# A change to a kernel

A Trainium2 kernel in raw Bass. Each change is traced through the code before it is run; then its result is given, and at the end why.

## The inputs

From the reference program:

~~~python
D_MODEL = 1024
BATCH = 1
SEQ = 256
DEPTH = 2
CTX_LEN = 256
GRID_W = 64
N_BRANCH = 4
BRANCH_W = D_MODEL // N_BRANCH
HEAD_DIM = 64
GDN_HEADS = BRANCH_W // HEAD_DIM
GDN_CHUNK = 64
CONV_K = 5
RET_HEADS = BRANCH_W // HEAD_DIM
RET_CHUNK = 128
GQA_HEADS = BRANCH_W // HEAD_DIM
GQA_KV_HEADS = 2
Q_BLOCK = 128
FNET_GROUPS = 4
FNET_GROUP_DIM = BRANCH_W // FNET_GROUPS
ROPE_THETA = 10000.0
ROPE_FREQS = HEAD_DIM // 4
D_FF = 2816
N_EXPERTS = 8
TOP_K = 2
N_DENSE = (DEPTH + 1) // 2
N_MOE = DEPTH // 2
EPS = 1e-6
A_QKV = 3 * BRANCH_W
A_Z = BRANCH_W
A_AB = 4 * GDN_HEADS
B_W = 4 * BRANCH_W
C_Q = GQA_HEADS * HEAD_DIM
C_KV = 2 * GQA_KV_HEADS * HEAD_DIM
D_W = FNET_GROUPS * FNET_GROUP_DIM
OFF_B = A_QKV + A_Z + A_AB
OFF_C = OFF_B + B_W
OFF_D = OFF_C + C_Q + C_KV
P_IN = OFF_D + D_W
kernel_name = "hybrid_dit_prefix_block"
_drawn_inputs = setup_inputs
def setup_inputs(seed: int = 0) -> dict:
    key = jax.random.key(seed)
    ks = jax.random.split(key, 28)
    f32 = jnp.float32
    D = D_MODEL
    def nrm(k, shape, scale):
        return jax.random.normal(k, shape, f32) * scale
    dt = jnp.exp(jax.random.uniform(ks[10], (DEPTH, 2, GDN_HEADS), f32, math.log(1e-3), math.log(1e-1)))
    ret_base = np.log(-np.log1p(-(2.0 ** (-5.0 - np.arange(RET_HEADS)))))
    return {
        "x": nrm(ks[0], (BATCH, SEQ, D), 1.0),
        "c": nrm(ks[1], (BATCH, D), 1.0),
        "ctx": nrm(ks[2], (BATCH, CTX_LEN, D), 1.0),
        "c_ctx": nrm(ks[3], (D,), 1.0),
        "ada_w": nrm(ks[4], (DEPTH, D, 6 * D), 0.5 * D ** -0.5),
        "ada_b": nrm(ks[5], (DEPTH, 6 * D), 0.02),
        "norm_g": 1.0 + nrm(ks[6], (DEPTH, 4, D), 0.05),
        "w_in": nrm(ks[7], (DEPTH, D, P_IN), D ** -0.5),
        "conv_w": nrm(ks[8], (DEPTH, CONV_K, A_QKV), CONV_K ** -0.5),
        "gdn_a_log": jnp.log(jax.random.uniform(ks[9], (DEPTH, 2, GDN_HEADS), f32, 1.0, 16.0)),
        "gdn_dt_bias": dt + jnp.log(-jnp.expm1(-dt)),
        "gdn_norm_g": 1.0 + nrm(ks[11], (DEPTH, HEAD_DIM), 0.05),
        "ret_log_decay_raw": jnp.asarray(ret_base, dtype=f32) + nrm(ks[12], (DEPTH, 2, RET_HEADS), 0.1),
        "ret_norm_g": 1.0 + nrm(ks[13], (DEPTH, BRANCH_W), 0.05),
        "qk_norm_g": 1.0 + nrm(ks[14], (DEPTH, 2, HEAD_DIM), 0.05),
        "w_branch": nrm(ks[15], (DEPTH, N_BRANCH, BRANCH_W, D), BRANCH_W ** -0.5),
        "w_gate": nrm(ks[16], (DEPTH, N_BRANCH, D, D), D ** -0.5),
        "b_gate": nrm(ks[17], (DEPTH, N_BRANCH, D), 0.02),
        "w_out": nrm(ks[18], (DEPTH, D, D), D ** -0.5),
        "ffn_w1": nrm(ks[19], (N_DENSE, D, D_FF), D ** -0.5),
        "ffn_w3": nrm(ks[20], (N_DENSE, D, D_FF), D ** -0.5),
        "ffn_w2": nrm(ks[21], (N_DENSE, D_FF, D), D_FF ** -0.5),
        "moe_router": nrm(ks[22], (N_MOE, D, N_EXPERTS), D ** -0.5),
        "moe_w1": nrm(ks[23], (N_MOE, N_EXPERTS, D, D_FF), D ** -0.5),
        "moe_w3": nrm(ks[24], (N_MOE, N_EXPERTS, D, D_FF), D ** -0.5),
        "moe_w2": nrm(ks[25], (N_MOE, N_EXPERTS, D_FF, D), D_FF ** -0.5),
    }
def setup_inputs(seed=0):
    import zlib
    import numpy as np
    out = dict(_drawn_inputs(seed))
    spreads = {}
    factors = {'gdn_norm_g': 2.739, 'ret_norm_g': 3.147, 'qk_norm_g': 6.115, 'b_gate': 5.327}
    for name, (base, spread) in spreads.items():
        noise = np.random.default_rng([zlib.crc32(name.encode()), seed]).standard_normal(out[name].shape)
        drawn = base * np.exp(spread * noise) if base else spread * noise
        out[name] = __import__('jax').numpy.asarray(drawn.astype(out[name].dtype))
    for name, factor in factors.items():
        out[name] = (out[name] * factor).astype(out[name].dtype)
    return out
~~~

## The kernel

This version passes the check below. Parts that the changes do not touch are left out, as marked.

~~~python
from collections import namedtuple
from contextlib import ExitStack
import concourse.bass as bass
from concourse import mybir
F32 = mybir.dt.float32
F32R = mybir.dt.float32r
F16 = mybir.dt.float16
I32 = mybir.dt.int32
ACT = mybir.ActivationFunctionType
ALU = mybir.AluOpType
AX = mybir.AxisListType.X
P = 128
D = 1024
KD = D // P
SEQ = 256
TOK = 2 * SEQ
NT = TOK // P
DEPTH = 2
BW = 256
HD = 64
# ... lines 21 to 23 left out
NF = D_FF // P
# ... lines 25 to 27 left out
MW = 32
# ... lines 29 to 52 left out
A_YT = A_FT + 2 * TOK
A_TR = A_YT + 4 * 2 * TOK
A_END = A_TR + 7168
A_GS = KD * TOK
A_HI = NF * TOK
V_BG, V_CONV = 0, 32
# ... lines 59 to 65 stand in the diff
    "x_hi": 8, "x_lo": 8, "w_hi": 22, "w_lo": 22, "w_used": 14, "ab_mm": 1, "ab_cp": 1,
    "pad_ok": 1, "win_mm": 23, "win_ok": 23, "conv_ok": 1, "silu_ok": 6, "ab_x": 1, "prm_e": 1, "ab_e": 1, "ab_ok": 1,
# ... lines 68 to 71 left out
    "gd_ng": 2, "gd_D": 4, "gd_E": 4, "gd_Eb": 4, "gd_Em": 1, "gd_kk": 2, "gd_M": 4, "gd_Xp": 2, "gd_Xv": 2, "gd_xt": 4, "gd_XT": 4,
    "gd_A": 4, "gd_R": 1, "gd_q": 2, "gd_k": 1, "qt_mm": 4, "qt_ok": 4,
    "lv_mm1": 10, "lv_T1": 20, "lv_mm2": 10, "lv_XT": 20, "lv_tp": 20, "lv_X": 20, "u_mm": 4, "u_ok": 4, "w_mm": 2, "w_ok": 2,
    "st_w": 14, "st_v": 14, "st_s": 14, "st_S": 14, "st_o": 16, "st_oc": 8, "st_oa": 8,
# ... lines 76 to 83 stand in the diff
    def __init__(self, semaphore, base):
        self.semaphore, self.base, self.raised = semaphore, base, 0
# ... lines 86 to 92 left out
def build_program(nc, d, out):
    with ExitStack() as ctx:
# ... lines 95 to 98 left out
        bank = [ctx.enter_context(nc.psum_tensor(f"bank{i}", [P, 512], F32)) for i in range(8)]
# ... lines 100 to 102 left out
        uT = sb("uT", [P, KD, TOK])
# ... lines 104 to 106 left out
        shift = sb("shift", [P, DEPTH, 2, KD, 2])
        scl = sb("scl", [P, DEPTH, 2, KD, 2])
        gpost = sb("gpost", [P, DEPTH, 2, KD, 2])
        stat = sb("stat", [P, 2, 4 * NT])
# ... lines 111 to 129 left out
        def area(at, *shape):
            n = 1
            for x in shape:
                n *= x
            v = arena[:, at:at + n]
            names = "abcd"[:len(shape)]
            if len(shape) == 1:
                return v
            return v.rearrange(f"p ({' '.join(names)}) -> p {' '.join(names)}",
                               **{names[i]: shape[i] for i in range(1, len(shape))})
# ... lines 140 to 153 left out
        GB = area(A_YT, 2, D)
# ... lines 155 to 158 left out
        qtil = area(A_TR + 4096, 2, NT, BW)
# ... lines 160 to 165 stand in the diff
        arena_at, u_at = nc.lookup_mloc(arena).addr, nc.lookup_mloc(uT).addr
# ... lines 167 to 169 left out
        GB_END = A_YT + 2 * D
        dsp = parts("dsp", arena_at + 4 * GB_END, 3 * D, 3, D)
        x_hi = [nc.alloc_sbuf_tensor_at(f"x_hi{q}", [P, n, TOK], F32R, offset=arena_at + 4 * at)
                for q, (n, at) in enumerate(((6, A_HI), (2, GB_END + 6 * D)))]
        x_lo = nc.alloc_sbuf_tensor_at("x_lo", [P, KD, TOK], F32R, offset=u_at)
# ... lines 175 to 181 stand in the diff
        win_hi = [nc.alloc_sbuf_tensor_at(f"win_hi{i}", [P, D], F32R, offset=arena_at + 4 * at)
                  for i, at in enumerate((A_YT + D, A_YT + 2 * D, A_YT, A_TR + D))]
        h_keep = nc.dram_tensor("h_keep", (P, 2, D), F32, kind="Internal").ap()
        abT = area(A_TR, TOK)
        sil0 = area(GB_END + 7 * D, 2, TOK)
# ... lines 187 to 210 left out
        hid = area(0, NF, TOK)
# ... lines 212 to 221 left out
        sig = [Signals(*[signal(name, l) for name in SIGNALS]) for l in range(DEPTH)]
# ... lines 223 to 235 left out
            def link(ins):
                n[0] += 1
                ins.then_inc(s, 1)
                eng.wait_ge(s, n[0])
# ... lines 240 to 319 left out
        PARTS = ([[0, 1], [2, 3]], [[2], [3]])
        def part_banks(l, g):
            return 2 * len(PARTS[l][g]) * g
        def part_rows(l, g, b):
            n = len(PARTS[l][g])
            return [(4 // n * b + q, slice(P * n * q, P * n * (q + 1))) for q in range(4 // n)]
        def part_columns(l, g):
            return slice(P * PARTS[l][g][0], P * (PARTS[l][g][-1] + 1))
        block = ctx.enter_context(nc.Block())
        @block.sync
        def _(sp):
# ... lines 331 to 337 left out
            for n, (src, shape) in enumerate(slots):
                if n in GATES:
                    sp.wait_ge(*sig[GATES.index(n)].w_mm(2))
                if n - 4 in GATES:
                    sp.wait_ge(*sig[GATES.index(n - 4)].st_o(8 if n - 4 == GATES[1] else 16))
# ... lines 343 to 347 left out
                if n == WIN_SLOT[1][0] + RING - 1:
                    sp.wait_ge(*sig[0].po_h2(NT))
# ... lines 350 to 364 left out
            for t in range(2):
                sp.wait_ge(*sig[1].po_h2(t + 1))
# ... lines 367 to 369 left out
        def _(pe):
            W = Weights(pe)
            def transpose(dst, src):
                return pe.transpose(dst, src, ident)
            def prenorm_T(g_xs, g_tp, g_ok, tiles):
                pe.wait_ge(*g_xs(len(tiles)))
                for k in range(KD):
                    if k >= 4:
                        pe.wait_ge(*g_ok[k % 2](k // 2 - 1))
# ... lines 379 to 384 stand in the diff
                    pe.matmul(bank[first + n][:, :], ones, diag[:, n], start=True, stop=True).then_inc(g_m.up, 1)
            def dense_experts_pe(s):
                with pe.Fori(0, NE // 2) as i:
                    for e in range(2):
                        at = PER * e
                        for c in range(NF // 2):
# ... lines 391 to 396 left out
                            for m in range(2):
                                f = 2 * c + m
                                pe.wait_ge(*s.f_hid(2 * NF * i + (NF * e + f - 1) + 2))
# ... lines 400 to 404 left out
                                mm.then_inc(s.f_mm.up, 1)
                            pe.wait_ge(*s.f_mm(2 * NF * i + (NF * e + 2 * c + 2)))
                            pe.sem_inc(slot_free, 2)
                        pe.wait_ge(*s.f_hid(2 * NF * i + (NF * (e + 1) + 2)))
                        pe.wait_ge(*s.f_acc(2 * i + (e + 1)))
# ... lines 410 to 424 left out
                        pe.sem_inc(s.f_out.up, 1)
            def sparse_experts_pe(s):
# ... lines 427 to 464 left out
                for e in range(NE):
# ... lines 466 to 485 left out
                    for f in range(NF):
# ... lines 487 to 490 left out
                        if f == 0:
                            pe.wait_ge(*a.f_acc(e + 1))
# ... lines 493 to 527 left out
            for l in range(DEPTH):
                s = sig[l]
                ctx_out = l < DEPTH - 1
# ... lines 531 to 537 stand in the diff
                    low = ring_lo[:, n % RING, :]
                    if c0 == OFF_AB:
# ... lines 540 to 542 left out
                        for p, u in enumerate((u_hi, x_lo)):
# ... lines 544 to 550 left out
                        pe.wait_ge(*s.ab_mm(1))
                    else:
# ... lines 553 to 560 stand in the diff
                            w = [win_hi[win_buffer(q)], low[:, D * half:D * (half + 1)]]
                            if c0 < OFF_Z or c0 == OFF_F:
                                for m in range(2):
                                    for k in range(4 * half, 4 * half + 4):
# ... lines 565 to 567 left out
                                        for p, (x, u) in enumerate(((0, u_hi), (0, x_lo), (1, u_hi))):
# ... lines 569 to 999 left out
                pe.wait_ge(*s.po_mm(len(tiles)))
# ... lines 1001 to 1004 left out
                else:
                    pe.wait_ge(*s.po_h1(1))
                gate_rows(s.gb_d2, s.gb_m2, 0 if ctx_out else 4, streams)
                if not ctx_out:
                    pe.wait_ge(*s.v_even(1))
                    pe.wait_ge(*s.v_odd(1))
                    pe.wait_ge(*s.po_h1(2))
# ... lines 1012 to 1019 left out
                if ctx_out:
                    pe.wait_ge(*s.gb_ok2(4))
                if ctx_out:
                    for q in range(2 * NF):
                        c, j, half = q // 4, q // 2 % 2, q % 2
                        pe.wait_ge(*g_wlo(MW + q + 1))
                        if c == 0:
                            pe.wait_ge(*g_xlo(KD + 4 * half + 4))
                        if c >= 2 and q % 4 == 0:
                            pe.wait_ge(*s.f_hid(2 * c - 2))
                        for k in range(4 * half, 4 * half + 4):
                            for m in range(2):
                                n = CW * (k % 4) + P * m
                                for i, (w, x) in enumerate(((0, x_high(k)), (0, x_lo[:, k, :]), (1, x_high(k)))):
                                    mm = pe.matmul(bank[4 * (c % 2) + 2 * j + m][:, :], dsp[w][:, q % 3, n:n + P], x,
# ... lines 1035 to 1057 stand in the diff
                    router_logits(1).then_inc(s.rlog.up, 1)
                    pe.wait_ge(*s.gb_ok2(2))
                    for k in range(KD):
                        for t in range(2):
                            mm = transpose(bank[2 + 2 * t + k // 4][:, P * (k % 4):P * (k % 4 + 1)],
                                           uT[:, k, SEQ + P * t:SEQ + P * (t + 1)])
                    mm.then_inc(moe.m_st.up, 1)
                    pe.wait_ge(*s.rcomb(3))
# ... lines 1066 to 1069 left out
                    rows_of(bank[0][:, 0:NE], ones, ones).then_inc(s.rlog.up, 1)
                    pe.matmul(bank[1][:, 0:NE], tri, msk[:, 0, :], start=True, stop=True)
                    rows_of(bank[1][:, NE:2 * NE], ones, tri).then_inc(s.rlog.up, 1)
                    pe.wait_ge(*s.rcomb(4))
# ... lines 1074 to 1080 left out
        def _(act):
# ... lines 1082 to 1088 left out
            def ada_copy(u):
# ... lines 1090 to 1092 left out
                act.copy(ada_rows[:, u % 2, :], bank[4 + u % 2][:, 0:CW]).then_inc(ada_row, 1)
            def dense_experts_act(s, sil):
                with act.Fori(0, NE) as e:
                    for f in range(NF):
                        act.wait_ge(*s.f_mm(NF * e + (f + 1)))
                        act.wait_ge(*s.f_hid(NF * e + (f + 1)))
                        act.activation(sil[:, f % 2, 0:SEQ], bank[f % 2][:, 0:SEQ], ACT.Silu).then_inc(s.f_sil.up, 1)
                act.wait_ge(*s.f_acc(NE + 1))
            def sparse_experts_act(s):
# ... lines 1102 to 1116 left out
                def hidden_high(e, c):
                    act.wait_ge(*a.f_sil(NF // 2 * e + c + 1))
                    act.copy(hTs[0][:, 2 * c:2 * c + 2, :],
                             bank[2 + c % 2][:, 0:2 * P].rearrange("p (a n) -> p a n", a=2)).then_inc(s.gq_on.up, 1)
# ... lines 1121 to 1128 left out
                for e in range(NE):
# ... lines 1130 to 1147 left out
                    act.copy(ysp[0][:, 512:D], bank[5][:, :]).then_inc(a.m_y.up, 1)
                act.wait_ge(*a.f_acc(NE + 1))
            def squares(g, g_h, tiles, at):
                for i, t in enumerate(tiles):
                    act.wait_ge(*g_h(i + 1))
                    square(g, t, i, at)
            def square(g, t, before, at):
                if before:
                    act.wait_ge(*g(before))
                act.activation(junk, h[:, t, :], ACT.Square, accum_out=stat[:, 0, at + t:at + t + 1]).then_inc(g.up, 1)
            def root(x, g_ready, g_done, n=1):
                act.wait_ge(*g_ready(n))
                act.activation(x, x, ACT.Sqrt).then_inc(g_done.up, 1)
            def evacuate(l, sub, g_tp, g_ok, tiles, k):
                act.wait_ge(*g_tp(k + 1))
                for st in ((0, 1) if len(tiles) == NT else (1,)):
                    ins = act.activation(uT[:, k, SEQ * st:SEQ * (st + 1)], bank[k % 4][:, SEQ * st:SEQ * (st + 1)],
                                         ACT.Identity, scale=scl[:, l, sub, k, 1 - st:2 - st],
                                         bias=shift[:, l, sub, k, 1 - st:2 - st])
                ins.then_inc(g_ok.up, 1)
            def gate_rows(g_m, g_ok, rows, first, streams):
# ... lines 1169 to 1181 stand in the diff
                tiles = list(range(NT)) if ctx_out else [2, 3]
                lo = 0 if ctx_out else SEQ
                g_whi, g_wlo, g_xhi, g_xlo, g_used = s.m_y, s.m_hTs, s.m_sel, s.m_sT, s.m_st
                if l == 0:
                    for u in range(FIRST):
                        ada_copy(u)
                        if 2 <= u < 2 + NT:
                            if u == 2:
                                act.wait_ge(h_in, 32)
# ... lines 1191 to 1201 stand in the diff
                def weight_high(q):
                    i = max(i for i in range(12) if win_half(i, 0) <= q)
# ... lines 1204 to 1215 stand in the diff
                for i, c0 in enumerate(c0 for part in WIN[:-1] for c0 in part):
                    toks = win_tiles(l, c0)
                    if c0 == OFF_AB:
                        act.wait_ge(*s.ab_mm(1))
                        act.copy(abT, bank[unit % 4][:, :]).then_inc(s.ab_cp.up, 1)
                        unit += 1
                    else:
                        for q in range(2):
                            if l:
                                act.wait_ge(*s.w_used(win_half(i, q) + 1))
                                weight_high(win_half(i, q) + 2)
# ... lines 1227 to 1242 left out
                            act.copy(dst, src).then_inc(s.win_ok.up, 1)
# ... lines 1244 to 1292 left out
                for n, (t, hh) in enumerate(work):
# ... lines 1294 to 1297 left out
                    act.activation(Pb[:, n % 2, 0:keys], bank[n % 2][:, 0:keys], ACT.Exp, bias=small[:, n:n + 1],
                                   scale=HD ** -0.5, accum_out=small[:, 16 + n:17 + n]).then_inc(s.gq_e.up, 1)
# ... lines 1300 to 1376 left out
                def gate(n):
# ... lines 1378 to 1381 left out
                    act.activation(area(A_TR, 2, TOK)[:, n % 2, lo:TOK], bank[4 * (n // 2 % 2) + n % 2][:, lo:TOK], ACT.Sigmoid,
                                   bias=colB[:, V_BG + 8 * br + c:V_BG + 8 * br + c + 1]).then_inc(s.mg_sig.up, 1)
# ... lines 1384 to 1431 left out
                def post_tile(i, t):
                    act.wait_ge(*s.po_mm(i + 1))
                    for hf in range(2):
                        if i or hf:
                            act.wait_ge(*s.po_sq1(2 * i + hf))
                        act.activation(scratch[:, 0:512], bank[2 * t + hf][:, :], ACT.Square,
                                       accum_out=stat[:, 1, 2 * t + hf:2 * t + hf + 1]).then_inc(s.po_sq1.up, 1)
# ... lines 1439 to 1446 left out
                def modulate_part(g):
                    n, st = len(PARTS[l][g]), PARTS[l][g][0] // 2
                    for b in range(1, 2 * n, 2):
                        act.wait_ge(*s.tp2(2 * n * g + b + 1))
                        for k, c in part_rows(l, g, b):
                            ins = act.activation(uT[:, k, part_columns(l, g)], bank[part_banks(l, g) + b][:, c], ACT.Identity,
                                                 scale=scl[:, l, 1, k, 1 - st:2 - st], bias=shift[:, l, 1, k, 1 - st:2 - st])
                        ins.then_inc(s.v_odd.up, 1)
                if ctx_out:
                    def ffn_high(g):
                        for k in range(KD):
                            b = k // 2
                            act.wait_ge(*(s.v_odd if b % 2 else s.v_even)(2 * g + b // 2 + 1))
                            act.copy(x_high(k)[:, part_columns(l, g)], uT[:, k, part_columns(l, g)]).then_inc(g_xhi.up, 1)
                    def ffn_weight(q):
                        act.wait_ge(slot_full[(FFN0 + q // 2) % RING], 16 * ((FFN0 + q // 2) // RING + 1))
                        if q >= 3:
                            act.wait_ge(*g_used(MW + q - 2))
                        act.copy(dsp[0][:, q % 3, :], half_slot(FFN0, q)).then_inc(g_whi.up, 1)
# ... lines 1466 to 1476 left out
                gate_rows(s.gb_m2, s.gb_ok2, GB, 0 if ctx_out else 4, streams)
                modulate_part(1)
                sil = area(A_TR, 2, TOK)
                if ctx_out:
# ... lines 1481 to 1483 left out
                    def hidden_silus(c):
                        act.wait_ge(*g_used(MW + 4 * c + 4))
                        for f in (2 * c, 2 * c + 1):
# ... lines 1487 to 1505 stand in the diff
                    act.wait_ge(*moe.m_st(1))
                    for t in range(2):
                        for q in range(2):
                            ins = act.copy(vns[0][:, t, 512 * q:512 * (q + 1)], bank[2 + 2 * t + q][:, :])
                    ins.then_inc(moe.m_y.up, 1)
                    act.wait_ge(*s.rcomb(4))
# ... lines 1512 to 1516 left out
                    for t in range(2):
                        if t:
                            act.wait_ge(*s.po_sq2(t))
                        act.activation(area(A_TR + 6144, D), macc[:, t, :], ACT.Square,
                                       accum_out=stat[:, 1, 10 + t:11 + t]).then_inc(s.po_sq2.up, 1)
                    root(stat[:, 1, 10:12], s.po_ss2, s.po_rs2)
        @block.gpsimd
        def _(pool):
            link = linker(pool, pool_chain)
            for l in range(DEPTH):
                s = sig[l]
                ctx_out = l < DEPTH - 1
                t0 = 0 if ctx_out else 2
                if l:
                    pool.wait_ge(*sig[0].po_h2(NT))
# ... lines 1532 to 1536 left out
                for hh in range(NH):
# ... lines 1538 to 1542 left out
                    pool.tensor_tensor(wf, wf, wb, ALU.add).then_inc(s.rt_wok.up, 1)
# ... lines 1544 to 1585 left out
        def _(v):
# ... lines 1587 to 1589 left out
            def mean_eps(x, n, g_ready):
                v.tensor_scalar(x, x, 1.0 / n, EPS, ALU.mult, ALU.add).then_inc(g_ready.up, 1)
            def inverse(x, g_done):
                v.wait_ge(*g_done(1))
                link(v.reciprocal(x, x))
            def normalise(g_sq, g_ss, g_rs, g_xs, tiles, at):
                v.wait_ge(*g_sq(len(tiles)))
                x = stat[:, 0, at + tiles[0]:at + NT]
                mean_eps(x, D, g_ss)
                inverse(x, g_rs)
                for t in tiles:
                    v.tensor_scalar(xs[:, t, :], h[:, t, :], stat[:, 0, at + t:at + t + 1], None, ALU.mult).then_inc(g_xs.up, 1)
            def evacuate(l, sub, g_tp, g_ok, tiles, k):
                v.wait_ge(*g_tp(k + 1))
                for st in ((0, 1) if len(tiles) == NT else (1,)):
                    ins = v.tensor_scalar(uT[:, k, SEQ * st:SEQ * (st + 1)], bank[k % 4][:, SEQ * st:SEQ * (st + 1)],
                                          scl[:, l, sub, k, 1 - st:2 - st], shift[:, l, sub, k, 1 - st:2 - st],
                                          ALU.mult, ALU.add)
                ins.then_inc(g_ok.up, 1)
            def modulation(l, part, rows):
# ... lines 1610 to 1612 left out
                bias = per_stream(ada_col[:, l, KD * part:KD * (part + 1)])
# ... lines 1614 to 1616 left out
                if what == 0:
                    return v.tensor_tensor(dst, rows, bias, ALU.add)
                raw = mod_raw[:, l, part - 1]
                link(v.tensor_tensor(raw, rows, bias, ALU.add))
                if what == 1:
                    return v.scalar_tensor_tensor(dst, raw, 1.0, gain, ALU.add, ALU.mult)
                return v.tensor_tensor(dst, raw, gain, ALU.mult)
            def gate_diag(l, sub, g_d, streams):
                for n in range(2 * len(streams)):
                    st = streams[n // 2]
                    for q in range(4):
# ... lines 1628 to 1649 stand in the diff
                sn = tab[:, 32:64].unsqueeze(1).to_broadcast([P, heads, 32])
                y = x.rearrange("p h (a n) -> p h a n", a=2)
# ... lines 1652 to 1656 left out
                v.tensor_tensor(y[:, :, 0], m[:, 0], m[:, 1], ALU.subtract)
                link(v.tensor_tensor(y[:, :, 1], m[:, 2], m[:, 3], ALU.add))
            def dense_experts_dve(s, sil):
                with v.Fori(0, NE) as e:
                    for f in range(NF):
                        v.wait_ge(*s.f_sil(NF * e + (f + 1)))
                        v.tensor_tensor(hid[:, f, 0:SEQ], sil[:, f % 2, 0:SEQ], bank[2 + f % 2][:, 0:SEQ],
                                        ALU.mult).then_inc(s.f_hid.up, 1)
                    v.wait_ge(*s.f_out(e + 1))
                    v.wait_ge(*s.f_acc(e + 1))
# ... lines 1667 to 1671 left out
                    ins.then_inc(s.f_acc.up, 1)
# ... lines 1673 to 1677 left out
            def sparse_experts_dve(s):
# ... lines 1679 to 1685 left out
                def low(g):
                    n = MOE0 + g // 2
                    v.wait_ge(*s.gq_o(g + 1))
                    v.tensor_tensor(wsp[1][:, g % 4, :], half_slot(MOE0, g), wsp[0][:, g % 4, :],
                                    ALU.subtract).then_inc(s.gq_pt.up, 1)
# ... lines 1691 to 1696 left out
                def hidden_low(e, c):
                    v.wait_ge(*s.gq_on(NF // 2 * e + c + 1))
                    v.tensor_tensor(hTs[1][:, 2 * c:2 * c + 2, :],
                                    bank[2 + c % 2][:, 0:2 * P].rearrange("p (a n) -> p a n", a=2),
                                    hTs[0][:, 2 * c:2 * c + 2, :], ALU.subtract).then_inc(a.m_hTs.up, 1)
# ... lines 1702 to 1707 left out
                def accumulate(e):
# ... lines 1709 to 1714 left out
                    ins.then_inc(a.f_acc.up, 1)
# ... lines 1716 to 1720 left out
                for e in range(NE):
# ... lines 1722 to 1742 left out
                    for hf in range(2):
                        ins = v.tensor_tensor(ysp[1][:, 512 * hf:512 * (hf + 1)], bank[4 + hf][:, :],
                                              ysp[0][:, 512 * hf:512 * (hf + 1)], ALU.subtract)
# ... lines 1746 to 1748 left out
            for l in range(DEPTH):
                s = sig[l]
                ctx_out = l < DEPTH - 1
                tiles = list(range(NT)) if ctx_out else [2, 3]
                t0 = tiles[0]
                streams = [0, 1] if ctx_out else [1]
                lo = 0 if ctx_out else SEQ
# ... lines 1756 to 1763 stand in the diff
                        ins = modulation(0, part, bank[6][:, 16 * part:16 * (part + 1)])
                    link(ins)
                    v.sem_inc(mod_ok, 1)
                def input_low(k):
                    v.wait_ge(*s.x_hi(k + 1))
                    v.tensor_tensor(x_lo[:, k, :], uT[:, k, :], u_hi[:, k, :], ALU.subtract).then_inc(s.x_lo.up, 1)
                def weight_low(q):
                    i = max(i for i in range(12) if win_half(i, 0) <= q)
                    n, words = WIN_SLOT[l][i], win_words(q - win_half(i, 0))
# ... lines 1773 to 1787 stand in the diff
                        x = conv_in[:, c, :, j:j + SEQ]
# ... lines 1789 to 1791 left out
                        else:
                            ins = v.scalar_tensor_tensor(o, x, w, o, ALU.mult, ALU.add)
                    link(ins)
                for q in range(1, 16):
                    weight_low(q)
# ... lines 1797 to 1801 left out
                    if q == 12:
                        v.wait_ge(*s.win_ok(9))
                        v.tensor_tensor(gs[:, 4], gs[:, 3], dtb.unsqueeze(1).to_broadcast([P, NT, 8]), ALU.add).then_inc(s.ab_x.up, 1)
# ... lines 1805 to 2144 left out
                if ctx_out:
                    def ffn_low(g):
                        for k in range(KD):
                            v.wait_ge(*g_xhi(KD * g + k + 1))
                            v.tensor_tensor(x_lo[:, k, part_columns(l, g)], uT[:, k, part_columns(l, g)],
                                            x_high(k)[:, part_columns(l, g)], ALU.subtract).then_inc(g_xlo.up, 1)
                    def ffn_weight(q):
                        v.wait_ge(*g_whi(MW + q + 1))
                        v.tensor_tensor(dsp[1][:, q % 3, :], half_slot(FFN0, q), dsp[0][:, q % 3, :],
                                        ALU.subtract).then_inc(g_wlo.up, 1)
                        if q % 2:
                            v.wait_ge(*g_wlo(MW + q + 1))
                            if q > 1:
                                v.sem_inc(slot_free, 1)
# ... lines 2159 to 2171 left out
                if ctx_out:
# ... lines 2173 to 2175 left out
                    def hidden_values(c):
                        for f in (2 * c, 2 * c + 1):
# ... lines 2178 to 2195 stand in the diff
                idx = iota[:, 0:NE].unsqueeze(1).to_broadcast([P, 2, NE])
# ... lines 2197 to 2199 left out
                def first_max(scores, m, pick):
                    link(v.tensor_reduce(m, scores, AX, ALU.max))
                    link(v.tensor_tensor(t_a, scores, along(m), ALU.is_equal))
                    link(v.scalar_tensor_tensor(t_b, idx, float(-NE), t_a, ALU.add, ALU.mult))
                    link(v.tensor_reduce(mi, t_b, AX, ALU.min))
                    link(v.tensor_scalar(mi, mi, float(NE), None, ALU.add))
# ... lines 2206 to 2213 left out
                v.sem_inc(s.rcomb.up, 1)
                v.wait_ge(*s.rcomb(2))
# ... lines 2216 to 2219 left out
                v.sem_inc(s.rcomb.up, 1)
# ... lines 2221 to 2224 left out
                v.wait_ge(*s.rlog(2))
                link(v.tensor_reduce(m1[:, 0:1], bank[0][:, 0:NE], AX, ALU.max))
                link(v.tensor_scalar(crowded[:, :], m1[:, 0:1], float(P), None, ALU.is_gt))
                v.sem_inc(s.f_hid.semaphore, 2)
                v.sem_inc(s.f_acc.semaphore, 1)
                v.sem_inc(s.rcomb.up, 1)
                v.wait_ge(*s.rlog(3))
# ... lines 2232 to 2329 left out
    up = np.stack([columns(a["ffn_w1"][0]), columns(a["ffn_w3"][0])], axis=1).reshape(NF, P, KD * CW)
# ... lines 2331 to 2353 left out
~~~

## The check

Each version is built for the chip and then run in the instruction-level simulator with its race detector on. The run must end, and the outputs must be finite and agree with the reference within bounds. A version can fail by a data race, a semaphore race, a deadlock, NaN or inf, wrong values, a read of memory that it has not written, or a refusal by the build. The simulator fills memory that was never written with NaN and refuses most reads of bytes that still belong to an earlier tile.

## Change 1, to the kernel above

~~~diff
--- before.py
+++ after.py
@@ -59,7 +59,8 @@
 REUSED = ("gq_s", "gq_max", "gq_e", "gq_pt", "gq_ptc", "gq_o", "gq_on")
 FOLLOWS = {"ssq2": "ssq1", "rms2": "gd_XT", "rs2": "qk_mm", "po_ss1": "qk_ok", "po_rs1": "rt_wok", "xs2": "xs1", "tp2": "tp1", "v_even": "u_even", "v_odd": "u_odd",
            "rt_tp": "gq_tp", "rt_T": "gq_T", "rt_yt": "gq_yt", "rt_y": "gq_y", "rt_rs": "gq_rs",
-           "u_mm": "gd_D", "u_ok": "gd_E", "qt_mm": "gd_M", "qt_ok": "gd_Eb", "gd_A": "gd_xt", "w_ok": "gd_ng", "w_mm": "gd_Xv"}
+           "u_mm": "gd_D", "u_ok": "gd_E", "qt_mm": "gd_M", "qt_ok": "gd_Eb", "gd_A": "gd_xt", "w_ok": "gd_ng", "w_mm": "gd_Xv",
+           "nx_ss": "gb_d1", "nx_rs": "gb_ok1"}
 SIGNALS = {
     "ssq1": 4, "rms1": 1, "rs1": 1, "xs1": 4, "tp1": 8, "u_even": 4, "u_odd": 4,
     "ssq2": 4, "rms2": 4, "rs2": 4, "xs2": 4, "tp2": 8, "v_even": 4, "v_odd": 4,
@@ -76,8 +77,8 @@
     "z_silu": 1, "gdy_sq": 1, "gdy_rs": 1, "gdy_n": 1, "gdy_tp": 2, "gdy_ok": 2,
     "br_hi": 3, "br_lo": 3, "mg_mm": 32, "mg_sig": 32, "mg_add": 32,
     "gb_d1": 4, "gb_m1": 4, "gb_ok1": 4, "gb_d2": 4, "gb_m2": 4, "gb_ok2": 4,
-    "po_mm": 4, "po_sq1": 8, "po_ss1": 4, "po_rs1": 4, "po_h1": 4, "po_sq2": 8, "po_ss2": 1, "po_rs2": 1, "po_h2": 4,
-    "f_mm": 0, "f_sil": 22, "f_hid": 22, "f_out": 1, "f_acc": 0, "rlog": 0, "rcomb": 0,
+    "po_mm": 4, "po_sq1": 8, "po_ss1": 4, "po_rs1": 4, "po_h1": 4, "po_sq2": 8, "po_ss2": 4, "po_rs2": 4, "po_h2": 4, "nx_ss": 4, "nx_rs": 4,
+    "f_mm": 0, "f_sil": 22, "f_hid": 22, "f_out": 4, "f_acc": 0, "rlog": 0, "rcomb": 0,
     "m_hTs": 98, "m_y": 98, "m_sel": 38, "m_st": 98, "m_sT": 38, "y_low": 0,
 }
 class Signal:
@@ -160,6 +161,7 @@
         kdec = [area(at, NT, BW) for at in (A_CO + 2048, A_TR + 6144)]
         decay_to = gs[:, 11, :, :].rearrange("p t n -> p (t n)").rearrange("p (c t x) -> p c t x", c=2, t=NT)
         xs, junk = area(A_TR, NT, D), area(A_TR + 4096, D)
+        xs_next, squared_y = area(8 * TOK, NT, D), area(16 * TOK, 512)
         accT = area(A_CI, KD, TOK)
         xs2, tmp2, GB1 = area(A_GS, NT, D), area(A_GS + NT * D, 2, 512), area(A_GS + (NT + 1) * D, 2, D)
         diag = area(A_TR + 5120, 4, 512)
@@ -175,7 +177,7 @@
         hsp = parts("hsp", arena_at + 4 * A_HI, 3 * TOK, 3, TOK)
         hsp0 = parts("hsp0", arena_at + 4 * (A_TR + 6144), TOK, TOK)
         def hidden_part(x, f):
-            return hsp[x][:, f % 3, :] if f else hsp0[x][:, :]
+            return hsp[x][:, f % 3, :] if 0 < f < NF - 1 else hsp0[x][:, :]
         gsp = [parts(f"gsp{i}", arena_at + 4 * at, D, D) for i, at in enumerate((A_GQ, A_GQ + 2 * D, A_GS))]
         u_hi = nc.alloc_sbuf_tensor_at("u_hi", [P, KD, TOK], F32R, offset=nc.lookup_mloc(h).addr)
         ring_lo = nc.alloc_sbuf_tensor_at("ring_lo", [P, RING, KD * CW], F32R, offset=nc.lookup_mloc(ring).addr)
@@ -379,6 +381,16 @@
                     for t in tiles:
                         last = transpose(bank[k % 4][:, P * t:P * (t + 1)], xs[:, t, P * k:P * (k + 1)])
                     last.then_inc(g_tp.up, 1)
+            def next_T(s, below, g):
+                pe.wait_ge(*below.po_h2(2 * g + 2))
+                for i, t in enumerate(PARTS[0][g]):
+                    pe.wait_ge(*s.xs1(t + 1))
+                    for b in range(4):
+                        for k, c in part_rows(0, g, b):
+                            mm = transpose(bank[part_banks(0, g) + b][:, c.start + P * i:c.start + P * (i + 1)],
+                                           xs_next[:, t, P * k:P * (k + 1)])
+                        if i:
+                            mm.then_inc(s.tp1.up, 1)
             def gate_rows(g_d, g_m, first, streams):
                 for n in range(2 * len(streams)):
                     pe.wait_ge(*g_d(n + 1))
@@ -531,7 +543,11 @@
                 tiles = list(range(NT)) if ctx_out else [2, 3]
                 lo = 0 if ctx_out else SEQ
                 g_whi, g_wlo, g_xhi, g_xlo, g_used = s.m_y, s.m_hTs, s.m_sel, s.m_sT, s.m_st
-                prenorm_T(s.xs1, s.tp1, (s.u_even, s.u_odd), range(NT))
+                if l == 0:
+                    prenorm_T(s.xs1, s.tp1, (s.u_even, s.u_odd), range(NT))
+                else:
+                    next_T(s, sig[0], 0)
+                    next_T(s, sig[0], 1)
                 unit = 0
                 for i, c0 in enumerate(c0 for part in WIN[:-1] for c0 in part):
                     n, toks = WIN_SLOT[l][i], win_tiles(l, c0)
@@ -553,8 +569,10 @@
                         for m in range(2):
                             if unit + m >= 4:
                                 pe.wait_ge(*s.win_ok(unit + m - 3))
+                            elif l == 0:
+                                pe.wait_ge(*(s.u_odd if m else s.u_even)(3 + i))
                             else:
-                                pe.wait_ge(*(s.u_odd if m else s.u_even)(3 + i))
+                                pe.wait_ge(*(s.u_even if i else s.u_odd)(m + 1))
                         for half in range(2):
                             q = win_half(i, half)
                             pe.wait_ge(*s.w_lo(q + 1))
@@ -1035,23 +1053,34 @@
                                                    start=(k == 0 and i == 0), stop=(k == KD - 1 and i == 2))
                         mm.then_inc(g_used.up, 1)
                     pe.wait_ge(*s.f_hid(NF - 2))
-                    for f in range(NF):
-                        q = 2 * NF + f
-                        pe.wait_ge(*g_wlo(MW + q + 1))
+                    def second_stage(f, t):
+                        for x, w in ((0, 0), (0, 1), (1, 0)):
+                            for hf in range(2):
+                                mm = pe.matmul(bank[2 * t + hf][:, :], hidden_part(x, f)[:, P * t:P * (t + 1)],
+                                               dsp[w][:, (2 * NF + f) % 3, 512 * hf:512 * (hf + 1)],
+                                               start=(f == 0 and x == w == 0), stop=(f == NF - 1 and x == 1))
+                        return mm
+                    for f in range(NF - 3):
+                        pe.wait_ge(*g_wlo(MW + 2 * NF + f + 1))
                         pe.wait_ge(*g_xlo(2 * KD + f + 1))
                         for t in (2, 3, 0, 1) if f == 0 else range(NT):
                             if f == t == 0:
                                 pe.wait_ge(*s.f_hid(NF))
-                            for x, w in ((0, 0), (0, 1), (1, 0)):
-                                for hf in range(2):
-                                    mm = pe.matmul(bank[2 * t + hf][:, :], hidden_part(x, f)[:, P * t:P * (t + 1)],
-                                                   dsp[w][:, q % 3, 512 * hf:512 * (hf + 1)],
-                                                   start=(f == 0 and x == w == 0), stop=(f == NF - 1 and x == 1))
+                            mm = second_stage(f, t)
                         mm.then_inc(g_used.up, 1)
+                    for t in range(NT):
+                        for f in range(NF - 3, NF):
+                            if t == 0:
+                                pe.wait_ge(*g_wlo(MW + 2 * NF + f + 1))
+                                pe.wait_ge(*g_xlo(2 * KD + f + 1))
+                            mm = second_stage(f, t)
+                            if t == NT - 1:
+                                mm.then_inc(g_used.up, 1)
+                        if t < NT - 1:
+                            mm.then_inc(s.f_out.up, 1)
                     W.n += 3 * NF // 2
                     pe.wait_ge(*g_used(MW + 3 * NF))
                     pe.sem_inc(s.f_out.up, 1)
-                    pe.wait_ge(*s.po_h2(2))
                 else:
                     pe.wait_ge(*s.v_even(2))
                     pe.wait_ge(*s.v_odd(2))
@@ -1169,13 +1198,23 @@
                 for n in range(2 * len(streams)):
                     act.wait_ge(*g_m(n + 1))
                     act.copy(rows[:, streams[n // 2], 512 * (n % 2):512 * (n % 2 + 1)], bank[first + n][:, :]).then_inc(g_ok.up, 1)
-            def post_squares(g, l, tiles):
-                for i, t in enumerate(tiles):
-                    for hf in range(2):
-                        if i or hf:
-                            act.wait_ge(*g(2 * i + hf))
-                        act.activation(area(A_TR + 6144, 512), bank[2 * t + hf][:, :], ACT.Square,
-                                       accum_out=stat[:, 1, 2 * t + hf:2 * t + hf + 1]).then_inc(g.up, 1)
+            def post_squares(s, t):
+                act.wait_ge(*s.f_out(t + 1))
+                for hf in range(2):
+                    if t or hf:
+                        act.wait_ge(*s.po_sq2(2 * t + hf))
+                    act.activation(squared_y, bank[2 * t + hf][:, :], ACT.Square,
+                                   accum_out=stat[:, 1, 2 * t + hf:2 * t + hf + 1]).then_inc(s.po_sq2.up, 1)
+                root(stat[:, 1, 8 + t:9 + t], s.po_ss2, s.po_rs2, t + 1)
+            def next_square(s, above, t):
+                act.wait_ge(*s.po_h2(t + 1))
+                square(above.ssq1, t, t, 0)
+            def next_part(s, g, b):
+                act.wait_ge(*s.tp1(4 * g + b + 1))
+                for k, c in part_rows(0, g, b):
+                    ins = act.activation(uT[:, k, part_columns(0, g)], bank[part_banks(0, g) + b][:, c], ACT.Identity,
+                                         scale=scl[:, 1, 0, k, 1 - g:2 - g], bias=shift[:, 1, 0, k, 1 - g:2 - g])
+                ins.then_inc(s.u_odd.up, 1)
             for l in range(DEPTH):
                 s = sig[l]
                 ctx_out = l < DEPTH - 1
@@ -1191,11 +1230,11 @@
                             square(s.ssq1, u - 2, u - 2, 0)
                     root(stat[:, 0, 0:NT], s.rms1, s.rs1)
                     act.wait_ge(mod_ok, 1)
-                else:
-                    squares(s.ssq1, sig[0].po_h2, range(NT), 0)
-                    root(stat[:, 0, 0:NT], s.rms1, s.rs1)
                 def input_high(k):
-                    act.wait_ge(*(s.u_odd if k % 2 else s.u_even)(k // 2 + 1))
+                    if l:
+                        act.wait_ge(*(s.u_even if k >= 4 else s.u_odd)(3 + k // 2 % 2))
+                    else:
+                        act.wait_ge(*(s.u_odd if k % 2 else s.u_even)(k // 2 + 1))
                     if l and k == 4:
                         act.wait_ge(kept, 16)
                     act.copy(u_hi[:, k, :], uT[:, k, :]).then_inc(s.x_hi.up, 1)
@@ -1204,12 +1243,21 @@
                     n, words = WIN_SLOT[l][i], win_words(q - win_half(i, 0))
                     act.wait_ge(slot_full[n % RING], 16 * (n // RING + 1))
                     act.copy(win_hi[win_buffer(q)][:, 0:words.stop - words.start], ring[:, n % RING, words]).then_inc(s.w_hi.up, 1)
-                for k in range(1, KD, 2):
-                    evacuate(l, 0, s.tp1, s.u_odd, range(NT), k)
-                    if k == 1:
-                        weight_high(0)
-                    input_high(k - 1)
-                    input_high(k)
+                if l == 0:
+                    for k in range(1, KD, 2):
+                        evacuate(l, 0, s.tp1, s.u_odd, range(NT), k)
+                        if k == 1:
+                            weight_high(0)
+                        input_high(k - 1)
+                        input_high(k)
+                else:
+                    weight_high(0)
+                    for b in range(2):
+                        next_part(s, 1, b)
+                        input_high(2 * b)
+                        input_high(2 * b + 1)
+                    for k in range(4, KD):
+                        input_high(k)
                 weight_high(1)
                 unit = 0
                 act.wait_ge(*s.pad_ok(1))
@@ -1487,19 +1535,35 @@
                             if f >= 2:
                                 act.wait_ge(*s.f_hid(f - 1))
                             act.activation(sil0[:, f % 2, :], bank[4 * (c % 2) + f % 2][:, :], ACT.Silu).then_inc(s.f_sil.up, 1)
-                    for q in range(2, 3 * NF):
+                    def hidden_high(f):
+                        act.wait_ge(*s.f_hid(f + 1))
+                        act.copy(hidden_part(0, f), hid[:, f, :]).then_inc(g_xhi.up, 1)
+                    for q in range(2, 3 * NF - 1):
                         ffn_weight(q)
                         f = q - 2 * NF
                         if f >= 0:
                             if f == 1:
                                 hidden_silus(NF // 2 - 1)
-                            act.wait_ge(*s.f_hid(f + 1))
-                            act.copy(hidden_part(0, f), hid[:, f, :]).then_inc(g_xhi.up, 1)
+                            hidden_high(f)
                         if q % 4 == 2 and 6 <= q < 2 * NF:
                             hidden_silus((q - 6) // 4)
-                    act.wait_ge(*s.f_out(1))
-                    post_squares(s.po_sq2, l, tiles)
-                    root(stat[:, 1, 8:12], s.po_ss2, s.po_rs2)
+                    hidden_high(NF - 1)
+                    ffn_weight(3 * NF - 1)
+                    above = sig[1]
+                    post_squares(s, 0)
+                    post_squares(s, 1)
+                    next_square(s, above, 0)
+                    post_squares(s, 2)
+                    root(stat[:, 0, 0:1], s.nx_ss, s.nx_rs, 1)
+                    next_square(s, above, 1)
+                    post_squares(s, 3)
+                    root(stat[:, 0, 1:2], s.nx_ss, s.nx_rs, 2)
+                    next_square(s, above, 2)
+                    next_part(above, 0, 0)
+                    next_square(s, above, 3)
+                    root(stat[:, 0, 2:3], s.nx_ss, s.nx_rs, 3)
+                    root(stat[:, 0, 3:4], s.nx_ss, s.nx_rs, 4)
+                    next_part(above, 0, 1)
                 else:
                     act.wait_ge(*s.rcomb(1))
                     act.activation(small[:, 188:190], small[:, 188:190], ACT.Exp).then_inc(s.rcomb.up, 1)
@@ -1628,22 +1692,31 @@
                         k = 4 * (n % 2) + q
                         ins = v.tensor_scalar(diag[:, n, P * q:P * (q + 1)], ident, gpost[:, l, sub, k, 1 - st:2 - st], None, ALU.mult)
                     ins.then_inc(g_d.up, 1)
-            def post_add(g_sq, g_ss, g_rs, g_gb, g_h, tiles):
-                t0, nt = tiles[0], len(tiles)
-                v.wait_ge(*g_sq(2 * nt))
-                ss = stat[:, 1, 0:8].rearrange("p (t a) -> p t a", a=2)
-                x = stat[:, 1, 8 + t0:12]
-                link(v.tensor_tensor(x, ss[:, t0:NT, 0], ss[:, t0:NT, 1], ALU.add))
-                mean_eps(x, D, g_ss)
-                inverse(x, g_rs)
-                v.wait_ge(*g_gb(nt))
-                for t in tiles:
-                    for hf in range(2):
-                        c = slice(512 * hf, 512 * (hf + 1))
-                        link(v.scalar_tensor_tensor(area(A_TR + 512 * hf, 512), bank[2 * t + hf][:, :],
-                                                    stat[:, 1, 8 + t:9 + t], GB[:, t // 2, c], ALU.mult, ALU.mult))
-                        ins = v.tensor_tensor(h[:, t, c], h[:, t, c], area(A_TR + 512 * hf, 512), ALU.add)
-                    ins.then_inc(g_h.up, 1)
+            def post_add(s, t):
+                v.wait_ge(*s.po_sq2(2 * t + 2))
+                x = stat[:, 1, 8 + t:9 + t]
+                link(v.tensor_tensor(x, stat[:, 1, 2 * t:2 * t + 1], stat[:, 1, 2 * t + 1:2 * t + 2], ALU.add))
+                mean_eps(x, D, s.po_ss2)
+                v.wait_ge(*s.po_rs2(t + 1))
+                link(v.reciprocal(x, x))
+                for hf in range(2):
+                    c = slice(512 * hf, 512 * (hf + 1))
+                    link(v.scalar_tensor_tensor(sil0[:, hf, :], bank[2 * t + hf][:, :], x, GB[:, t // 2, c], ALU.mult, ALU.mult))
+                    ins = v.tensor_tensor(h[:, t, c], h[:, t, c], sil0[:, hf, :], ALU.add)
+                ins.then_inc(s.po_h2.up, 1)
+            def next_norm(s, above, t):
+                v.wait_ge(*above.ssq1(t + 1))
+                x = stat[:, 0, t:t + 1]
+                mean_eps(x, D, s.nx_ss)
+                v.wait_ge(*s.nx_rs(t + 1))
+                link(v.reciprocal(x, x))
+                v.tensor_scalar(xs_next[:, t, :], h[:, t, :], x, None, ALU.mult).then_inc(above.xs1.up, 1)
+            def next_part(s, g, b):
+                v.wait_ge(*s.tp1(4 * g + b + 1))
+                for k, c in part_rows(0, g, b):
+                    ins = v.tensor_scalar(uT[:, k, part_columns(0, g)], bank[part_banks(0, g) + b][:, c],
+                                          scl[:, 1, 0, k, 1 - g:2 - g], shift[:, 1, 0, k, 1 - g:2 - g], ALU.mult, ALU.add)
+                ins.then_inc(s.u_even.up, 1)
             def rope(x, tmp, t, heads):
                 tab = consts[:, C_ROPE + 64 * (t - 2):C_ROPE + 64 * (t - 1)]
                 cs = tab[:, 0:32].unsqueeze(1).to_broadcast([P, heads, 32])
@@ -1756,8 +1829,7 @@
                 g_whi, g_wlo, g_xhi, g_xlo, g_used = s.m_y, s.m_hTs, s.m_sel, s.m_sT, s.m_st
                 if l == 0:
                     v.wait_ge(h_in, 32)
-                normalise(s.ssq1, s.rms1, s.rs1, s.xs1, range(NT), 0)
-                if l == 0:
+                    normalise(s.ssq1, s.rms1, s.rs1, s.xs1, range(NT), 0)
                     v.wait_ge(col_in, 16)
                     v.wait_ge(ada_sum, FIRST)
                     for part in range(2):
@@ -1773,15 +1845,24 @@
                     v.wait_ge(*s.w_hi(q + 1))
                     v.tensor_tensor(ring_lo[:, n % RING, words], ring[:, n % RING, words],
                                     win_hi[win_buffer(q)][:, 0:words.stop - words.start], ALU.subtract).then_inc(s.w_lo.up, 1)
-                for k in range(0, KD, 2):
-                    evacuate(l, 0, s.tp1, s.u_even, range(NT), k)
-                    if k == 0:
-                        weight_low(0)
-                    else:
-                        input_low(k - 2)
-                        input_low(k - 1)
-                input_low(6)
-                input_low(7)
+                if l == 0:
+                    for k in range(0, KD, 2):
+                        evacuate(l, 0, s.tp1, s.u_even, range(NT), k)
+                        if k == 0:
+                            weight_low(0)
+                        else:
+                            input_low(k - 2)
+                            input_low(k - 1)
+                    input_low(6)
+                    input_low(7)
+                else:
+                    weight_low(0)
+                    input_low(0)
+                    input_low(1)
+                    for b in (2, 3):
+                        next_part(s, 1, b)
+                    for k in range(2, KD):
+                        input_low(k)
                 def convolution(j):
                     for c in range(6):
                         o = conv_out[:, c, :].rearrange("p (a n) -> p a n", a=2)
@@ -2178,18 +2259,33 @@
                             v.wait_ge(*s.f_sil(f + 1))
                             v.tensor_tensor(hid[:, f, :], sil0[:, f % 2, :], bank[4 * (c % 2) + 2 + f % 2][:, :],
                                             ALU.mult).then_inc(s.f_hid.up, 1)
-                    for q in range(2, 3 * NF):
+                    def hidden_low(f):
+                        v.wait_ge(*g_xhi(2 * KD + f + 1))
+                        v.tensor_tensor(hidden_part(1, f), hid[:, f, :], hidden_part(0, f),
+                                        ALU.subtract).then_inc(g_xlo.up, 1)
+                    for q in range(2, 3 * NF - 1):
                         ffn_weight(q)
                         f = q - 2 * NF
                         if f == 1:
                             hidden_values(NF // 2 - 1)
                         if f >= 0:
-                            v.wait_ge(*g_xhi(2 * KD + f + 1))
-                            v.tensor_tensor(hidden_part(1, f), hid[:, f, :], hidden_part(0, f),
-                                            ALU.subtract).then_inc(g_xlo.up, 1)
+                            hidden_low(f)
                         if q % 4 == 2 and 6 <= q < 2 * NF:
                             hidden_values((q - 6) // 4)
-                    post_add(s.po_sq2, s.po_ss2, s.po_rs2, s.gb_ok2, s.po_h2, tiles)
+                    hidden_low(NF - 1)
+                    ffn_weight(3 * NF - 1)
+                    above = sig[1]
+                    v.wait_ge(*s.gb_ok2(4))
+                    post_add(s, 0)
+                    post_add(s, 1)
+                    next_norm(s, above, 0)
+                    post_add(s, 2)
+                    next_norm(s, above, 1)
+                    post_add(s, 3)
+                    next_norm(s, above, 2)
+                    next_norm(s, above, 3)
+                    for b in (2, 3):
+                        next_part(above, 0, b)
                     continue
                 v.wait_ge(*s.rlog(1))
                 lg, pick1, pick2, msk, t_a, t_b = (route[:, i] for i in range(6))
~~~

### Trace

**Step 1. The hunks in order.**
- FOLLOWS puts `nx_ss` behind `gb_d1` and `nx_rs` behind `gb_ok1`. In SIGNALS, `po_ss2`, `po_rs2` and `f_out` rise to 4, and `nx_ss`, `nx_rs` are new with 4.
- `xs_next` is at arena words 4096..8191 and `squared_y` at 8192..8703.
- `hidden_part` sends f = 21 to `hsp0`.
- PE gains `next_T`, writing banks 0..3 and then 4..7 and raising `tp1`. Layer 1 uses it in place of `prenorm_T`, with new waits on `u_odd`/`u_even`.
- PE's second stage runs the last three f per tile and raises `f_out` four times. `pe.wait_ge(*s.po_h2(2))` leaves.
- ACT: `post_squares` is per tile and ends in a `root`. `next_square` and `next_part` are new, `input_high` waits differently, and the tail is interleaved.
- DVE: `post_add` is per tile with temporaries in `sil0`. `next_norm` and `next_part` are new, and the tail is interleaved in its own order.

**Step 2. Does the last use of `hsp0` overwrite f = 0 too early?** `hidden_high(21)` now precedes `ffn_weight(65)`. The previous `ffn_weight(64)` waited `g_used(MW+62)`, which means f = 17 has been consumed. PE consumes in order, so f = 0 is long finished. Slot 0 of `hsp`, still held by f = 18, is avoided because `0 < f < NF - 1` excludes 21.

**Step 3. Are three weight slots enough for the per-tile order?** The last f values 19, 20, 21 take q = 63, 64, 65 and slots 0, 1, 2. Writing q = 65 needs `g_used(MW+63)`, which is raised by f = 18 in the first loop. PE at t = 0 waits each `g_wlo` and `g_xlo`, and neither depends on the last three `g_used`. The `g_used` count is 44 + 19 + 3 = 66, so `g_used(MW + 3*NF)` is reached and `m_st` stays at 98. The three matmul increments give `f_out` 1..3, and the `sem_inc` after that wait gives 4. The Trainium skill's TensorE page says MATMULs complete in program order, so tile t's banks are finished at `f_out(t+1)`.

**Step 4. Do the new buffers touch live bytes?** `xs_next` is `hid` rows 8..15 and `squared_y` is row 16. PE's `g_xlo(2*KD+22)` comes before any `f_out`, so both the high and the low readers of `hid` are done. With `A_YT` = `A_TR` - 4096, `GB_END` is `A_TR` - 2048. `dsp` therefore spans `A_TR` - 2048 to `A_TR` + 4096, `junk` begins at +4096, `sil0` takes 5120..6143 and `hsp0` takes 6144..7167. These are disjoint while PE still reads `dsp`. Pool's layer-1 writes after `po_h2(NT)` stand in omitted lines, so their overlap with `xs_next` cannot be judged.

**Step 5. PSUM.** Tile t owns banks 2t and 2t+1. DVE reads them after `po_sq2(2*t+2)`, so ACT has finished with them. `next_T` g = 0 waits `po_h2(2)` before banks 0..3, and g = 1 waits `po_h2(4)` before banks 4..7. `part_rows(0, g, b)` gives k = 2b and 2b+1 at columns 0 and 256, and i adds 128, so each bank is filled before its `tp1`. ACT then takes b = 0, 1 and DVE takes b = 2, 3, from separate banks.

**Step 6. The shared semaphores.** DVE raises `gb_d1` and `nx_ss`, and ACT raises `gb_ok1` and `nx_rs`. Layer 0 uses four and then four. The base arithmetic is in omitted lines, but the counts agree with a base of 4 for the new pair.

**Step 7. Can ACT and DVE get through their tails in the orders written?** ACT issues `post_squares(s, 0)`, `post_squares(s, 1)`, `next_square(s, above, 0)`, `post_squares(s, 2)`, and then `root(stat[:, 0, 0:1], s.nx_ss, s.nx_rs, 1)`. DVE issues `post_add(s, 0)`, `post_add(s, 1)`, `next_norm(s, above, 0)`, `post_add(s, 2)`.

First trip:
- ACT passes `f_out(1)` and raises `po_sq2` to 2, then waits `po_ss2(1)` in `root`.
- DVE passes `po_sq2(2)`, and `mean_eps` raises `po_ss2` to 1.
- ACT raises `po_rs2` to 1, and DVE finishes with `po_h2` = 1.

Second trip: the same with `po_sq2` 4, `po_ss2` 2, `po_rs2` 2 and `po_h2` 2. ACT's `next_square(0)` waits `po_h2(1)`, which is met, and raises `above.ssq1` to 1.

Third stretch:
- DVE enters `next_norm(0)`. `above.ssq1(1)` is met and `mean_eps(x, D, s.nx_ss)` raises `nx_ss` to 1. DVE then stands at `v.wait_ge(*s.nx_rs(t + 1))`, which is `nx_rs(1)`.
- ACT enters `post_squares(s, 2)`. `f_out(3)` arrives and `po_sq2` goes to 5 and 6. ACT then reaches the function's last line, `root(stat[:, 1, 8 + t:9 + t], s.po_ss2, s.po_rs2, t + 1)`, which waits `po_ss2(3)`.

**Step 8. Who can raise either value?** In layer 0 `po_ss2` is raised only by `mean_eps(x, D, s.po_ss2)` inside `post_add`. The third raise belongs to `post_add(s, 2)`, which follows `next_norm(s, above, 0)` in DVE's stream. `nx_rs` is raised only by the ACT `root` calls naming it, and the first follows `post_squares(s, 2)` in ACT's stream. `po_ss2` follows no other name in FOLLOWS, and nothing there follows it. `nx_rs` sits above the four `gb_ok1` raises, so those cannot meet `nx_rs(1)`.

Each wait blocks its own in-order stream. ACT needs `po_ss2(3)` from a DVE instruction behind `nx_rs(1)`, and DVE needs `nx_rs(1)` from an ACT instruction behind `po_ss2(3)`. That is a cycle on every schedule. With DVE's order as printed, an ACT `root` for tile 0 that raises `nx_rs`, issued ahead of the `root` inside `post_squares(2)`, would be needed, and the printed order has none.

**Step 9. Remaining places.** PE in layer 1 would pass `po_h2(2)` in `next_T` and then stop at `above.xs1(1)`, because `next_norm(0)` never ends. The layer-1 `input_high` waits are consistent: `u_odd` 3, 4 cover k = 0..3 and `u_even` 3, 4 cover k = 4..7. They also come after `xs1(4)`, and `input_high` waits `kept` at k = 4, so `u_hi` over `h` would be ordered. `weight_high(0)` over `GB` would come after `po_h2(4)`. Apart from PE's stop at `xs1(1)`, none of this is reached.

**Step 10. Weighing.** The slots, banks and overlays that can be seen hold. Pool's omitted writes remain a possible fault, but one that would come later. The crossed waits of step 7 are certain and arise at the end of layer 0. The forecast is that the run stops with ACT on `po_ss2(3)`, DVE on `nx_rs(1)` and PE on `xs1(1)`: a deadlock.

Verdict before the run: it deadlocks (chance of passing: 3 in 100).

### Result

The version deadlocked.

~~~text
DeadlockException: Deadlock detected!
simulate(): machine quiescent with 63 timeline(s) still parked — deadlock:
  core 0 I-17755: parked on SemWait { wait: SyncWait { sync_type: semaphore, id: 211, ant_name: Some("po_ss2"), wait_mode: sem_ge_imm, wait_value: Some(3), wait_reg: None }, receive_overhead_ns: 8 }
  core 0 I-20739: parked on SemWait { wait: SyncWait { sync_type: semaphore, id: 213, ant_name: Some("po_h2"), wait_mode: sem_ge_imm, wait_value: Some(4), wait_reg: None }, receive_overhead_ns: 35 }
[cut]
~~~

## Trying a fix

Step 7 found this. The first parked wait, `po_ss2` at 3, is ACT's in the `root` of `post_squares(s, 2)`; `po_h2` at 4 is a waiter behind it, and the cut hides DVE's `nx_rs(1)`. DVE must issue `post_add` 2 and 3 before `next_norm` 0 and 1, matching ACT's printed order.

~~~diff
--- before.py
+++ after.py
@@ -2279,8 +2279,8 @@
                     post_add(s, 0)
                     post_add(s, 1)
+                    post_add(s, 2)
                     next_norm(s, above, 0)
-                    post_add(s, 2)
+                    post_add(s, 3)
                     next_norm(s, above, 1)
-                    post_add(s, 3)
                     next_norm(s, above, 2)
                     next_norm(s, above, 3)
~~~

The third and fourth `po_ss2` raises now precede DVE's waits for `nx_rs(1)` and `nx_rs(2)`, as ACT's order demands. `xs1(2)` then lets PE raise `tp1(1)` before ACT's last two squares, so the tail ends. No count or buffer changes. The deadlock hid all of layer 1: likely the largest risk is a left-out Pool write over `xs_next` after `po_h2(NT)`, then the new semaphore bases. The visible orders all hold, so passing is favoured. Chance of passing: 80 in 100.

The patched version passed the check.

The run confirms that the swapped DVE calls end the deadlock and that the check finds no second fault behind it; the patched version was not run on a chip. The patch cures the crossing at tiles 2 and 3. `next_norm` 0 now follows `post_add` 2, and `next_norm` 1 follows `post_add` 3. "DVE must issue" is too strong, since reordering ACT's roots is another place to mend. "before ACT's last two squares" is not assured: ACT waits `tp1(1)` only between `next_square` 2 and 3.

## Why change 1 failed

The rule comes from the code: two in-order streams may wait on each other, but two such waits deadlock if each engine's raise stands behind its own wait for the other. One raise behind a wait is safe when the raise which that wait needs comes first in the other stream. The kernel before change 1 kept this because one `po_ss2`/`po_rs2` root served all four tiles, and the next norm's root came only after each tile's `po_h2`. The debugging page of the Trainium skill names unsatisfiable semaphore waits as a hang cause, so a chip would hang too; this was not run.

The trace in hindsight. The forecast was right, by the true cause; steps 7 and 8 decided it. The recount of step 3 holds: 44 + 19 + 3 = 66 `g_used` raises. The same crossing of `nx_rs(2)` with `po_ss2(4)` was not named in the trace; the patch mends it too. Step 6 rested on left-out base arithmetic, and step 4 left Pool's omitted writes open. The patched version leaves `xs_next` and the bases as they were, so its pass closes both doubts, for the simulator only. PE's stop at `xs1(1)` is not in the printed part of the message.

To carry over. When a batched step between two engines is split per tile and interleaved with another handshake, list both engines' waits and raises in issue order and check that no wait, one at the end of a helper included, needs a raise that stands behind a wait which only a later raise of the waiting engine can meet.
